# A change to a kernel

A Trainium2 kernel in raw Bass for eight cores. Each change is traced through the code before it is run; then its result is given, and at the end why.

## The inputs

From the reference program:

~~~python
D_MODEL = 1024
BATCH = 16
SEQ = 2048
DEPTH = 2
GRID_W = 64
CTX_LEN = 256
N_EVEN = (DEPTH + 1) // 2
N_ODD = DEPTH // 2
A_WIDTH = D_MODEL // 2
DIFF_HEADS = 4
DIFF_DH = 64
DIFF_VDIM = 2 * DIFF_DH
DIFF_QK = DIFF_HEADS * 2 * DIFF_DH
B_WIDTH = DIFF_HEADS * DIFF_VDIM
EVEN_IN = 3 * A_WIDTH + 2 * DIFF_QK + B_WIDTH
EVEN_MIX = A_WIDTH + B_WIDTH
C_WIDTH = D_MODEL // 2
C_GROUPS = 4
C_GROUP_DIM = C_WIDTH // C_GROUPS
NA_HEADS = 8
NA_DH = 64
D_WIDTH = NA_HEADS * NA_DH
ODD_IN = C_WIDTH + 3 * D_WIDTH
ODD_MIX = C_WIDTH + D_WIDTH
NA_KR_MAX = 8
NA_KC = 16
D_FF = 2816
N_EXPERTS = 8
TOP_K = 2
D_FF_EXPERT = 3584
ROPE_THETA = 10000.0
LN_EPS = 1e-5
RMS_EPS = 1e-5
Q_BLOCK = 128
NEG_INF = -1e30
DEEPNORM_ALPHA = (2 * DEPTH) ** 0.25
DEEPNORM_BETA = (8 * DEPTH) ** -0.25
kernel_name = 'hybrid_diffusion_conv_diffattn_fnet_natten_moe'
def setup_inputs(seed: int = 0) -> dict:
    key = jax.random.key(seed)
    ks = jax.random.split(key, 32)
    d = D_MODEL
    beta = DEEPNORM_BETA
    def nrm(k, shape, scale):
        return jax.random.normal(k, shape, jnp.float32) * scale
    return {
        'x': nrm(ks[0], (BATCH, SEQ, d), 1.0),
        'c': nrm(ks[1], (BATCH, d), 1.0),
        'ctx': nrm(ks[2], (BATCH, CTX_LEN, d), 1.0),
        'c_ctx': nrm(ks[3], (d,), 1.0),
        'w_mod': nrm(ks[4], (DEPTH, d, 6 * d), d ** -0.5),
        'b_mod': nrm(ks[5], (DEPTH, 6 * d), 0.02),
        'ln_g': 1.0 + nrm(ks[6], (DEPTH, 2, d), 0.02),
        'ln_b': nrm(ks[7], (DEPTH, 2, d), 0.02),
        'e_w_in': nrm(ks[8], (N_EVEN, d, EVEN_IN), d ** -0.5),
        'e_conv': nrm(ks[9], (N_EVEN, 3, A_WIDTH), 3 ** -0.5),
        'e_lam_q1': nrm(ks[10], (N_EVEN, DIFF_DH), 0.1),
        'e_lam_k1': nrm(ks[11], (N_EVEN, DIFF_DH), 0.1),
        'e_lam_q2': nrm(ks[12], (N_EVEN, DIFF_DH), 0.1),
        'e_lam_k2': nrm(ks[13], (N_EVEN, DIFF_DH), 0.1),
        'e_subln_g': 1.0 + nrm(ks[14], (N_EVEN, DIFF_VDIM), 0.02),
        'e_w_o': nrm(ks[15], (N_EVEN, EVEN_MIX, d), beta * EVEN_MIX ** -0.5),
        'e_ffn_gate': nrm(ks[16], (N_EVEN, d, D_FF), d ** -0.5),
        'e_ffn_up': nrm(ks[17], (N_EVEN, d, D_FF), d ** -0.5),
        'e_ffn_down': nrm(ks[18], (N_EVEN, D_FF, d), beta * D_FF ** -0.5),
        'o_w_in': nrm(ks[19], (N_ODD, d, ODD_IN), d ** -0.5),
        'o_rpb': nrm(ks[20], (N_ODD, NA_HEADS, 2 * NA_KR_MAX - 1, 2 * NA_KC - 1), 0.1),
        'o_w_o': nrm(ks[21], (N_ODD, ODD_MIX, d), beta * ODD_MIX ** -0.5),
        'o_router': nrm(ks[22], (N_ODD, d, N_EXPERTS), d ** -0.5),
        'o_exp_gate': nrm(ks[23], (N_ODD, N_EXPERTS, d, D_FF_EXPERT), d ** -0.5),
        'o_exp_up': nrm(ks[24], (N_ODD, N_EXPERTS, d, D_FF_EXPERT), d ** -0.5),
        'o_exp_down': nrm(ks[25], (N_ODD, N_EXPERTS, D_FF_EXPERT, d), beta * D_FF_EXPERT ** -0.5),
    }
~~~

## The kernel

This version passes the check below. Parts that the changes do not touch are left out, as marked.

~~~python
import contextlib
import itertools
import math
import numpy as np
import ml_dtypes
import concourse.bass as bass
import concourse.mybir as mybir
from concourse.ap import AP
from concourse.bass_utils import run_bass_kernel_spmd
F32 = mybir.dt.float32
BF16 = mybir.dt.bfloat16
I32 = mybir.dt.int32
# ... lines 13 to 26 left out
LAM_INIT0 = 0.8 - 0.6 * math.exp(-0.3 * 0)
D_FF = 2816
N_EXP = 8
D_FFE = 3584
GRID_W = 64
CHE = D_FFE // 128
NGRP = CHE // 4
TM = 512
MAXROW = 4096 + TM
class Sched:
    ENGS = ("pe", "act", "dve", "pool", "sp")
    def __init__(self, nc):
# ... lines 39 to 51 stand in the diff
    def end_capture(self):
        c = self.ops
        self.ops = self._stack.pop()
        return c
    def extend_interleaved(self, lists):
        n = max(len(l) for l in lists)
        for i in range(n):
            for l in lists:
                if i < len(l):
                    self.ops.append(l[i])
    def barrier(self, fn):
        self.ops.append(dict(eng="dve", fn=fn, reads=(), writes=(), dma=False, semkey=None,
                             barrier=True))
    def run(self):
        nc = self.nc
        ops = self.ops
        n = len(ops)
# ... lines 69 to 76 left out
        for i, o in enumerate(ops):
            if not o["dma"] and not o["barrier"]:
                last_any[o["eng"]] = i
            if o["barrier"]:
                keep = set(last_on_eng.values()) | set(dma_since_barrier)
                if last_barrier is not None:
# ... lines 83 to 101 left out
            for w in wr:
                if w in last_w:
                    d.add((last_w[w], "waw"))
                for q in readers.get(w, ()):
# ... lines 106 to 112 left out
            for (j, kind) in d:
                if j == i:
                    continue
                pj = ops[j]
# ... lines 117 to 119 left out
                if pj["eng"] == o["eng"]:
                    if o["eng"] == "pe":
# ... lines 122 to 125 left out
            if o.get("pace") in last_any:
                keep.add(last_any[o["pace"]])
            if o.get("free"):
# ... lines 129 to 132 left out
            if last_barrier is not None:
# ... lines 134 to 137 left out
            else:
                last_on_eng[o["eng"]] = i
        needed = [False] * n
        for i in range(n):
            for j in deps[i]:
                needed[j] = True
        sig = [None] * n
        cnt = {}
        for i, o in enumerate(ops):
            if o["dma"]:
                key = ("dma", o["semkey"])
                cnt[key] = cnt.get(key, 0) + 16
                sig[i] = (key, cnt[key], 16)
            elif needed[i]:
# ... lines 152 to 157 stand in the diff
        for i, o in enumerate(ops):
            e = o["eng"]
            w = {}
            for j in deps[i]:
                key, val, _ = sig[j]
                if val > w.get(key, 0):
                    w[key] = val
            for key, val in w.items():
                if key[0] == "dma" and issued.get(key, 0) > val and not (o["dma"] and ("dma", o["semkey"]) == key):
                    print("SCHED WARNING: partial DMA-sem wait", key, val, issued[key], "op", i, o["eng"])
            if o["dma"]:
                issued[("dma", o["semkey"])] = sig[i][1]
            wl = []
            for key, val in w.items():
                if waited[e].get(key, 0) >= val:
                    continue
                waited[e][key] = val
                wl.append((key, val))
            streams[e].append((i, wl))
        with contextlib.ExitStack() as st:
            sems = {}
            for s in sig:
                if s is not None and s[0] not in sems:
                    sems[s[0]] = st.enter_context(nc.semaphore("s%d" % len(sems)))
            self.n_sems = len(sems)
            block = st.enter_context(nc.Block())
            def make(engname):
                def emit(eng, items, mode):
                    for (i, wl) in items:
# ... lines 187 to 193 stand in the diff
                        inst = fn(eng) if fn is not None else eng.nop()
# ... lines 195 to 215 stand in the diff
            block.vector(make("dve"))
            block.gpsimd(make("pool"))
            block.sync(make("sp"))
def host_consts():
    c = {}
    c["ident"] = np.eye(128, dtype=np.float32).astype(ml_dtypes.bfloat16)
    c["ones"] = np.ones((128, 128), dtype=np.float32).astype(ml_dtypes.bfloat16)
    t = np.arange(L, dtype=np.int32)
    row = (t // GRID_W).astype(np.float32)
    col = (t % GRID_W).astype(np.float32)
    nf = 16
    inv = (np.float32(10000.0) ** (-np.arange(nf, dtype=np.float32) / np.float32(nf))).astype(np.float32)
# ... lines 228 to 247 left out
    vi = vf[:, 3:12, :].copy()
# ... lines 249 to 253 left out
CONST_DT = dict(ident=BF16, ones=BF16, ropec=BF16, ropes=BF16, dft_cl=BF16, dft_sl=BF16,
                dft_cc=BF16, dft_sc=BF16, namask=F32, trist=BF16)
W_SHAPES = dict(
# ... lines 257 to 264 left out
class K:
    def __init__(self, NB=2, stop=None, dumps=()):
# ... lines 267 to 272 left out
        self.S = Sched(nc)
# ... lines 274 to 278 left out
        for k, shp in W_SHAPES.items():
            T[k] = nc.dram_tensor(k, list(shp), F32, kind="ExternalInput")
        T["wgu"] = nc.dram_tensor("wgu", [N_EXP * NGRP, 128, 8192], F32, kind="ExternalInput")
        T["wdn"] = nc.dram_tensor("wdn", [N_EXP * 2, 128, CHE * 512], F32, kind="ExternalInput")
        T["wgub"] = nc.dram_tensor("wgub", [N_EXP * NGRP * 128 * 16384], U8, kind="Internal")
        T["wdnb"] = nc.dram_tensor("wdnb", [N_EXP * 2 * 128 * CHE * 1024], U8, kind="Internal")
        self.NTM = (NB * L * 2 - N_EXP) // TM + N_EXP
        T["hs"] = nc.dram_tensor("hs", [N_EXP * MAXROW * D * 2], U8, kind="Internal")
        T["ys"] = nc.dram_tensor("ys", [self.NTM * TM, D], F32, kind="Internal")
# ... lines 288 to 296 left out
        for k, v in hc.items():
# ... lines 298 to 322 left out
    def dump(self, name, ap, shape, dt, reads):
# ... lines 324 to 327 left out
        self.S.dma("sp", lambda e, t=t, ap=ap: e.dma_start(out=t.ap(), in_=ap), reads=reads,
                   writes=[("dbg", name)], semkey=("dbg", name))
        self.final_reads.append(("dbg", name))
    def phase_barrier(self):
        bt = self.bar_tile
        self.S.barrier(lambda e: e.memset(bt[:, 0:1], 0.0))
    def build(self):
        nc = self.nc
        S = self.S
        self.final_reads = []
        with contextlib.ExitStack() as st:
# ... lines 339 to 341 left out
            self.psum = st.enter_context(nc.psum_tensor("psum", [128, 8, 512], F32))
            self.ident = st.enter_context(nc.sbuf_tensor("ident_sb", [128, 128], BF16))
            self.ones = st.enter_context(nc.sbuf_tensor("ones_sb", [128, 128], BF16))
            self.bar_tile = st.enter_context(nc.sbuf_tensor("bar", [128, 4], F32))
            self.small = st.enter_context(nc.sbuf_tensor("small", [128, 64], F32))
            NG = self.NB * 4
# ... lines 348 to 367 left out
            self.iot = st.enter_context(nc.sbuf_tensor("iot", [128, 32], F32))
# ... lines 369 to 371 left out
            S.dma("sp", lambda e: e.dma_start(out=self.ident[:], in_=T["ident"].ap()), writes=["ident"], semkey="c_ident")
            S.dma("sp", lambda e: e.dma_start(out=self.ones[:], in_=T["ones"].ap()), writes=["ones"], semkey="c_ones")
            S.dma("sp", lambda e: e.dma_start(out=self.trist[:], in_=T["trist"].ap()), writes=["trist"], semkey="c_trist")
            self.phase_mod()
            self.moe_init()
            for b in range(self.NB):
                if self.stop == "mod":
                    break
                self.layer0(b)
                if self.stop and self.stop.startswith("l0"):
                    continue
                self.layer1(b)
            if not self.stop:
                self.moe()
# ... lines 386 to 391 stand in the diff
    def mod_list(self, i, ngs, offs, obm, omo, bank):
        S, T, R = self.S, self.T, self.R
        ps = self.psum
        nw = len(offs)
        wm = [self.view(o, (8, 512), F32) for o in offs]
        bms = [self.view(obm + j * 2048, (512,), F32) for j in range(2)]
        mos = [self.view(omo + j * 2048, (512,), F32) for j in range(2)]
        def load(n):
            ng, k = ngs[n], n % nw
            wsrc = T["w_mod"].ap()[i].rearrange("(k p) n -> p k n", p=128)[:, :, ng * 512:(ng + 1) * 512]
            S.dma("sp", lambda e: e.dma_start(out=wm[k], in_=wsrc), writes=[("wm", k)], semkey=("wm", k))
        def bload(n):
            ng, k = ngs[n], n % 2
            S.dma("sp", lambda e: e.dma_start(out=bms[k][0:R, :], in_=flat_ap(T["b_mod"], i * 6144 + ng * 512, [[0, R], [1, 512]])),
                  writes=[("bmod", k)], semkey=("bmod", k))
        def group(n):
            ng, w, bm, mo, k2 = ngs[n], wm[n % nw], bms[n % 2], mos[n % 2], n % 2
            def mm(e):
# ... lines 410 to 412 left out
            S.op("pe", mm, reads=["scT", ("wm", n % nw)], writes=[("ps", bank)])
            S.op("dve", lambda e: e.tensor_tensor(out=mo[0:R, :], in0=ps[0:R, bank, :], in1=bm[0:R, :], op=ALU.add),
                 reads=[("ps", bank), ("bmod", k2)], writes=[("mo", k2)])
            if ng // 2 in (1, 4):
                S.op("dve", lambda e: e.tensor_scalar(out=mo[0:R, :], in0=mo[0:R, :], scalar1=1.0, scalar2=None, op0=ALU.add),
                     reads=[("mo", k2)], writes=[("mo", k2)])
# ... lines 419 to 422 left out
            S.dma("sp", lambda e: e.dma_start(out=T["modv"].ap()[i][:, ng * 512:(ng + 1) * 512], in_=mo[0:R, :]),
                  reads=[("mo", k2)], writes=[("modv", i, ng)], semkey=("modv", k2))
# ... lines 425 to 436 left out
    def phase_mod(self):
        S, T, R, NB = self.S, self.T, self.R, self.NB
# ... lines 439 to 441 left out
        for r in range(R):
# ... lines 443 to 446 left out
            S.dma("sp", lambda e, src=src, r=r: e.dma_start(out=cT[:, :, r:r + 1], in_=src,
# ... lines 448 to 452 left out
        S.ops.extend(ml[0])
        sm = self.small
        lq = self.view(1024, (4, 64), F32)
        for n_, nm in enumerate(("e_lam_q1", "e_lam_k1", "e_lam_q2", "e_lam_k2")):
            S.dma("sp", lambda e, n_=n_, nm=nm: e.dma_start(out=lq[0:1, n_, :], in_=T[nm].ap()),
                  writes=[("lq", n_)], semkey=("lq", n_))
        junk = self.view(2048, (64,), F32)
        for h_ in range(2):
            S.op("dve", lambda e, h_=h_: e.tensor_tensor(out=junk[0:1, :], in0=lq[0:1, 2 * h_, :], in1=lq[0:1, 2 * h_ + 1, :], op=ALU.mult),
                 reads=[("lq", 2 * h_), ("lq", 2 * h_ + 1)], writes=["junk"])
            S.op("dve", lambda e, h_=h_: e.reduce_sum(out=sm[0:1, h_:h_ + 1], in_=junk[0:1, :], axis=AX.X),
                 reads=["junk"], writes=[("sm", h_)])
# ... lines 465 to 470 left out
        S.dma("sp", lambda e: e.dma_start(out=T["lamd"].ap()[0:1, 0:1], in_=sm[0:1, 5:6]),
              reads=[("sm", 5)], writes=["lamd"], semkey="lamd")
        S.dma("sp", lambda e: e.dma_start(out=sm[:, 8:9], in_=flat_ap(T["lamd"], 0, [[0, 128], [1, 1]])),
              reads=["lamd"], writes=["neglam"], semkey="neglam")
        S.dma("sp", lambda e: e.dma_start(out=sm[:, 10:11], in_=flat_ap(T["e_subln_g"], 0, [[1, 128], [1, 1]])),
# ... lines 476 to 478 left out
        for l in ml[1:]:
            S.ops.extend(l)
        self.dump("small", sm[:, :], (128, 64), F32, ["gsc", "neglam"])
    def bc_load(self, slot_ap, key, layer, row, j):
        T = self.T
        src = flat_ap(T["modv"], (layer * self.R + row) * 6144 + j * 1024, [[0, 128], [1, 1024]])
        self.S.dma("sp", lambda e: e.dma_start(out=slot_ap, in_=src), reads=[("modv", layer, 2 * j), ("modv", layer, 2 * j + 1)],
                   writes=[key], semkey=key)
    def bc_load_ln(self, slot_ap, key, name, layer, s):
        T = self.T
        src = flat_ap(T[name], (layer * 2 + s) * 1024, [[0, 128], [1, 1024]])
        self.S.dma("sp", lambda e: e.dma_start(out=slot_ap, in_=src), writes=[key], semkey=key)
    def modulate_transpose(self, xt, xkey, sc, sckey, sh, shkey, tmp, tmpkey, hb, hbkey, t, banks, h32=None, h32key=None):
        S = self.S
        ps = self.psum
        S.op("dve", lambda e: e.tensor_tensor(out=tmp, in0=xt, in1=sc, op=ALU.mult),
             reads=[xkey, sckey], writes=[tmpkey])
        if h32 is None:
            S.op("dve", lambda e: e.tensor_tensor(out=hb, in0=tmp, in1=sh, op=ALU.add),
                 reads=[tmpkey, shkey], writes=[hbkey])
        else:
            S.op("dve", lambda e: e.tensor_tensor(out=h32, in0=tmp, in1=sh, op=ALU.add),
                 reads=[tmpkey, shkey], writes=[h32key])
            S.op("act", lambda e: e.copy(out=hb, in_=h32), reads=[h32key], writes=[hbkey])
        for half in range(2):
            bank = banks[half]
            def tr(e, half=half, bank=bank):
                for kk in range(4):
                    k = half * 4 + kk
                    ins = e.matmul(ps[:, bank, kk * 128:(kk + 1) * 128], hb[:, k * 128:(k + 1) * 128],
                                   self.ident[:, :], start=True, stop=True)
                return ins
# ... lines 511 to 518 left out
        S = self.S
# ... lines 520 to 537 left out
        if val not in self._eps:
# ... lines 539 to 572 left out
def _tm_tile(self, b, layer, t, mode, wr_b=None, wo=None):
    S, T = self.S, self.T
    ps = self.psum
# ... lines 576 to 586 left out
    S.dma("sp", lambda e: e.dma_start(out=X, in_=src), reads=rk, writes=[kX], semkey=kX)
# ... lines 588 to 641 left out
    for half in range(2):
        bank = min(2 * r + half, 2) if (mode == "s3" and layer == 0) else 2 * r + half
        def tr(e, half=half, bank=bank):
            for kk in range(4):
                k = half * 4 + kk
                ins = e.matmul(ps[:, bank, kk * 128:(kk + 1) * 128], hb[:, k * 128:(k + 1) * 128], self.ident[:, :], start=True, stop=True)
            return ins
# ... lines 649 to 655 left out
def _tm_phase(self, b, layer, mode, wr_b=None, wo=None):
    S = self.S
# ... lines 658 to 686 left out
    S = self.S
# ... lines 688 to 701 left out
    S = self.S
# ... lines 703 to 715 left out
def _precast(self, n):
    S, T = self.S, self.T
    ngu = N_EXP * NGRP
    nd = N_EXP * 2
    for _ in range(n):
# ... lines 721 to 724 left out
        if i >= nd:
            i -= nd
            S.dma("pool", lambda e, i=i: e.dma_start(out=T["wgub"].ap().bitcast(BF16)[i * 1048576:(i + 1) * 1048576].rearrange("(a b) -> a b", b=2048),
                                                     in_=T["wgu"].ap()[i].rearrange("p (a b) -> (p a) b", b=2048)),
                  writes=[("wgub", i)], semkey="pc", free=True, pace="pe")
        else:
            j = i
            S.dma("pool", lambda e, j=j: e.dma_start(out=T["wdnb"].ap().bitcast(BF16)[j * (CHE * 65536):(j + 1) * (CHE * 65536)].rearrange("(a b) -> a b", b=1792),
                                                     in_=T["wdn"].ap()[j].rearrange("p (a b) -> (p a) b", b=1792)),
                  writes=[("wdnb", j)], semkey="pc", free=True, pace="pe")
K.precast = _precast
def _proj_fm(self, wst, wkeys, t0, size, bank):
    ps = self.psum
    def mm(e):
# ... lines 739 to 745 left out
    S = self.S
# ... lines 747 to 774 left out
def _l0_proj(self, b):
    S, T = self.S, self.T
    ps = self.psum
# ... lines 778 to 803 left out
    S.dma("sp", lambda e: e.dma_start(out=ropec, in_=T["ropec"].ap()), writes=["ropec"], semkey="ropec")
    S.dma("sp", lambda e: e.dma_start(out=ropes, in_=T["ropes"].ap()), writes=["ropes"], semkey="ropes")
    for c0 in (0, 257, 258, 2307):
        S.op("dve", lambda e, c0=c0: e.memset(ubuf[:, c0:c0 + 1], 0.0), writes=[("upad", c0)])
    def wload(dst, key, t0, n):
        S.dma("pool", lambda e: e.dma_start(out=dst.rearrange("p t k c -> p t (k c)"), in_=wt[t0:t0 + n].rearrange("t p f -> p t f")),
              writes=[key], semkey=key)
# ... lines 811 to 814 left out
        bank = t % 4
# ... lines 816 to 825 left out
    def proj(w, wkey, which, t0, size, bank):
        def mm(e):
# ... lines 828 to 835 left out
    def q_unit(hd, ti):
        t0, size = TOK_TILES[ti]
        w, wk = wqk[hd % 2], ("wqk", hd % 2)
# ... lines 839 to 848 left out
        for i, (bk, tab, tk) in enumerate(((bA, co, "ropec"), (bA, si, "ropes"), (bB, si, "ropes"), (bB, co, "ropec"))):
# ... lines 850 to 869 left out
    def c_conv(j, ti):
        t0, size = TOK_TILES[ti]
        w, wk = wcv[j % 2], ("wcv", j % 2)
# ... lines 873 to 886 left out
    def c_unit(j, ti):
        t0, size = TOK_TILES[ti]
        w, wk = wcv[j % 2], ("wcv", j % 2)
# ... lines 890 to 926 left out
def _l0_attn(self, b):
    S, T = self.S, self.T
    ps = self.psum
# ... lines 930 to 977 left out
    def front(n):
# ... lines 979 to 989 left out
        def mm(e):
# ... lines 991 to 1013 left out
    def rest(n):
        kind, g, kb = seq[n]
        for fn in events.pop(n, ()):
# ... lines 1017 to 1023 left out
        def mm(e):
# ... lines 1025 to 1069 left out
    en = [0]
# ... lines 1071 to 1092 left out
    S, T = self.S, self.T
    ps = self.psum
# ... lines 1095 to 1131 left out
def _router_tile(self, h32, hkey, wr_b, lt, junk, junkkey, r):
    S = self.S
    ps = self.psum
# ... lines 1135 to 1139 left out
    for half in range(2):
        bank = 4 + 2 * r + half
        def trl(e, half=half, bank=bank):
# ... lines 1143 to 1151 left out
    def mml(e):
        n_ = 0
# ... lines 1154 to 1163 left out
def _moe_init(self):
    S = self.S
    S.op("dve", lambda e: e.memset(self.rmask[:, :, :], 1.0), writes=["rmask"])
    S.op("dve", lambda e: e.memset(self.rmask[:, :, 0:1], 0.0), reads=["rmask"], writes=["rmask"])
    for e_ in range(N_EXP):
        S.op("dve", lambda e, e_=e_: e.memset(self.ebase[:, e_:e_ + 1], float(e_ * MAXROW)), writes=[("ebase", e_)])
    S.op("dve", lambda e: e.tensor_copy(out=self.rpos[:, :], in_=self.ebase[:, :]),
         reads=[("ebase", e_) for e_ in range(N_EXP)], writes=["rpos"])
    for i in range(32):
        S.op("dve", lambda e, i=i: e.memset(self.iot[:, i:i + 1], float(i)), writes=[("iot", i)])
    S.op("dve", lambda e: e.memset(self.zt[:, :], 0.0), writes=["zfill"])
def _pad_rows(self):
    S, T = self.S, self.T
    ps = self.psum
# ... lines 1178 to 1182 left out
    for j in range(4):
        S.op("dve", lambda e, j=j: e.tensor_scalar(out=pu[:, j, :], in0=pf, scalar1=float(j * 128), scalar2=None, op0=ALU.add), reads=["rpad"], writes=[("rpu", j)])
# ... lines 1185 to 1193 left out
def _route_group(self, b, g):
    S, T = self.S, self.T
    ps = self.psum
# ... lines 1197 to 1250 left out
def _moe_table(self):
    S = self.S
# ... lines 1253 to 1260 left out
    S.op("dve", lambda e: e.tensor_scalar(out=n, in0=n, scalar1=float(TM - 1), scalar2=None, op0=ALU.add), reads=["mt", "mcnt"], writes=["mt"])
    S.op("dve", lambda e: e.tensor_copy(out=ti[:, 0, 0:8], in_=n), reads=["mt"], writes=["mti"])
    S.op("dve", lambda e: e.tensor_scalar(out=ti[:, 0, 8:16], in0=ti[:, 0, 0:8], scalar1=int(math.log2(TM)), scalar2=None, op0=ALU.arith_shift_right),
# ... lines 1264 to 1268 left out
    S.op("dve", lambda e: e.tensor_tensor(out=f[:, :, :], in0=self.iot[:, :].unsqueeze(1).to_broadcast([128, 8, 32]),
                                          in1=_bcast_last(end, 32), op=ALU.is_ge), reads=["mt"], writes=["mtf"])
    ex, rw = g_[:, 1, :], g_[:, 2, :]
    S.op("dve", lambda e: e.tensor_reduce(out=ex, in_=f[:, :, :].rearrange("p e i -> p i e"), axis=AX.X, op=ALU.add), reads=["mtf"], writes=["mex"])
    S.op("dve", lambda e: e.tensor_scalar(out=ex, in0=ex, scalar1=float(N_EXP - 1), scalar2=None, op0=ALU.min), reads=["mex"], writes=["mex"])
    h_ = self.view(0, (8, 32), F32)
    S.op("dve", lambda e: e.tensor_tensor(out=h_[:, :, :], in0=f[:, :, :], in1=_bcast_last(dcn, 32), op=ALU.mult), reads=["mtf", "mdc"], writes=["mth"])
    S.op("dve", lambda e: e.tensor_tensor(out=f[:, 0:7, :], in0=f[:, 0:7, :], in1=_bcast_last(n[:, 0:7], 32), op=ALU.mult), reads=["mtf", "mt"], writes=["mtf"])
    S.op("dve", lambda e: e.tensor_reduce(out=rw, in_=f[:, 0:7, :].rearrange("p e i -> p i e"), axis=AX.X, op=ALU.add), reads=["mtf"], writes=["mrw"])
    S.op("dve", lambda e: e.tensor_tensor(out=rw, in0=self.iot[:, :], in1=rw, op=ALU.subtract), reads=["mrw"], writes=["mrw"])
    md = g_[:, 3, :]
    S.op("dve", lambda e: e.tensor_reduce(out=md, in_=h_[:, :, :].rearrange("p e i -> p i e"), axis=AX.X, op=ALU.add), reads=["mth"], writes=["mtv"])
    S.op("dve", lambda e: e.tensor_scalar(out=md, in0=md, scalar1=cnt[:, 0:1], scalar2=None, op0=ALU.add), reads=["mtv", "mcnt"], writes=["mtv"])
    S.op("dve", lambda e: e.scalar_tensor_tensor(out=md, in0=rw, scalar=-float(TM), in1=md, op0=ALU.mult, op1=ALU.add), reads=["mrw", "mtv"], writes=["mtv"])
# ... lines 1283 to 1288 stand in the diff
    v = g_[:, 3, :]
    def emit(slot, src, srck, mul, add):
        S.op("dve", lambda e: e.tensor_scalar(out=v, in0=src, scalar1=float(mul), scalar2=float(add), op0=ALU.mult, op1=ALU.add),
             reads=[srck], writes=["mtv"])
        S.op("dve", lambda e: e.tensor_copy(out=ti[:, slot, :], in_=v), reads=["mtv"], writes=[("mtt", slot)])
    for gr in range(NGRP):
        emit(1 + gr, ex, "mex", NGRP * 128 * 16384, gr * 128 * 16384)
    for n_ in range(2):
        emit(8 + n_, ex, "mex", 2 * 128 * CHE * 1024, n_ * 128 * CHE * 1024)
    nz, zz = h_[:, 2, :], h_[:, 3, :]
    S.op("dve", lambda e: e.tensor_scalar(out=nz, in0=h_[:, 0, :], scalar1=1.0, scalar2=None, op0=ALU.min), reads=["mth"], writes=["mnz"])
    S.op("dve", lambda e: e.tensor_scalar(out=zz, in0=nz, scalar1=-1.0, scalar2=1.0, op0=ALU.mult, op1=ALU.add), reads=["mnz"], writes=["mzz"])
# ... lines 1301 to 1303 left out
    emit(10, rw, "mrw", D * 2, 0)
    dl = g_[:, 1, 8:16]
    S.op("dve", lambda e: e.tensor_tensor(out=dl, in0=end, in1=n, op=ALU.subtract), reads=["mt", "mex"] + [("mtt", 8 + n_) for n_ in range(2)], writes=["mdl"])
    S.op("dve", lambda e: e.scalar_tensor_tensor(out=dl, in0=dl, scalar=float(TM), in1=self.ebase[:, :], op0=ALU.mult, op1=ALU.subtract),
# ... lines 1308 to 1316 left out
    for e_ in range(N_EXP):
        S.op("dve", lambda e, e_=e_: e.tensor_scalar(out=sf[:, 2 * NS:3 * NS], in0=sf[:, 0:NS], scalar1=float(e_ * MAXROW), scalar2=dd[:, e_:e_ + 1],
                                                     op0=ALU.is_ge, op1=ALU.mult), reads=["msf", "mdd"], writes=["mst"])
# ... lines 1320 to 1323 left out
def _moe(self):
    S, T = self.S, self.T
    ps = self.psum
# ... lines 1327 to 1330 left out
    NTM = self.NTM
    o = 0
    hid = self.view(o, (CHE, 512), BF16)
    o += CHE * 1024
    hT = [self.view(o + i * 8192, (8, 512), BF16) for i in range(2)]
# ... lines 1336 to 1338 left out
    wd = [self.view(o + i * CHE * 1024, (CHE, 512), BF16) for i in range(2)]
    o += 2 * CHE * 1024
# ... lines 1341 to 1347 left out
    hg = [hflat[:, 8192 + i * 4096:8192 + (i + 1) * 4096].rearrange("p (s d) -> p s d", s=4) for i in range(2)]
    uid = [0]
    def dyn(e, slot, i, tens, nbytes, fn):
        uid[0] += 1
        with e.register("dyn%d" % uid[0]) as r:
            e.reg_load(r, self.mti[0:1, slot, i:i + 1])
            v = e.snap(r, donate=True, min_val=0, max_val=tens.shape[0] - nbytes)
            return fn(tens.ap()[bass.ds(v, nbytes)])
    pck = [("wgub", i) for i in range(N_EXP * NGRP)] + [("wdnb", j) for j in range(N_EXP * 2)]
    hsk = [("hs", G, k, t) for G in range(self.NB * 4) for k in range(2) for t in range(4)]
    def loads_g(i, gr):
        w = wg[(i * NGRP + gr) % 3]
        S.dma("sp", lambda e: dyn(e, 1 + gr, i, T["wgub"], 128 * 16384, lambda a: e.dma_start(
            out=w.rearrange("p a b c -> p (a b c)").bitcast(U8), in_=a.rearrange("(p f) -> p f", p=128))),
              tile=i, reads=[("mtt", 1 + gr), ("mtt", 15)] + pck, writes=[("mwg", (i * NGRP + gr) % 3)], semkey=("mwg", (i * NGRP + gr) % 3))
    def loads_d(i, n_):
        S.dma("sp", lambda e: dyn(e, 8 + n_, i, T["wdnb"], 128 * CHE * 1024, lambda a: e.dma_start(
            out=wd[n_].rearrange("p a b -> p (a b)").bitcast(U8), in_=a.rearrange("(p f) -> p f", p=128))),
              tile=i, reads=[("mtt", 8 + n_), ("mtt", 15)] + pck, writes=[("mwd", n_)], semkey=("mwd", n_))
    def load_h(i):
# ... lines 1368 to 1388 stand in the diff
        for c4 in range(4):
            c = gr * 4 + c4
            pr = c % 2
            for which, bank in ((0, pr), (1, 2 + pr)):
                def mk(N, which=which, bank=bank, c4=c4):
                    def mm(e):
                        for k in range(8):
# ... lines 1396 to 1425 stand in the diff
    for s_ in range(4):
        S.op("dve", lambda e, s_=s_: e.memset(yo[s_], 0.0), writes=[("myo", s_, 0), ("myo", s_, 1)])
    for eg in ("pe", "act", "dve", "sp"):
        S.op(eg, lambda e: e.nop(), reads=md)
    load_h(0)
    for gr in range(3):
# ... lines 1432 to 1438 stand in the diff
                load_h(i + 1)
            gateup(i, gr)
# ... lines 1441 to 1448 stand in the diff
                loads_d(i + 1, n_)
    self.ysk = [("ys", i, s_) for i in range(NTM) for s_ in range(4)]
K.moe = _moe
def _combine(self):
    S, T = self.S, self.T
    self.phase_barrier()
    NBUF = 6
    o = 0
    bcs = []
    for i in range(2 + self.NB):
        bcs.append(self.view(o, (1024,), F32))
# ... lines 1460 to 1470 left out
    def loads(n):
# ... lines 1472 to 1475 left out
        S.dma("sp", lambda e: e.dma_start(out=X, in_=T["xres"].ap()[b, 256 + lt * 128:256 + (lt + 1) * 128, :]), writes=[("cX", r)], semkey=("cX", r))
# ... lines 1477 to 1480 left out
    def comp(n):
# ... lines 1482 to 1506 left out
        S.dma("sp", lambda e: e.dma_start(out=T["out"].ap()[b, lt * 128:(lt + 1) * 128, :], in_=Z), reads=[("cZ", r)], writes=[("out", b, lt)],
              semkey=("cout", r))
        self.final_reads.append(("out", b, lt))
    N = len(tiles)
# ... lines 1511 to 1524 left out
def _ffn_l0(self, b):
    S, T = self.S, self.T
    ps = self.psum
# ... lines 1528 to 1534 left out
    wg = [take(8192, (2, 8, 256), BF16) for _ in range(4)]
    wd = [take(11264, (11, 512), BF16) for _ in range(4)]
    hid = take(NCF * 1024, (NCF, 512), BF16)
    bcs = [take(4096, (1024,), F32) for _ in range(8)]
    X = [take(4096, (1024,), F32) for _ in range(2)]
    Y = [take(4096, (1024,), F32) for _ in range(2)]
    W = [take(4096, (1024,), F32) for _ in range(2)]
    hb = [take(2048, (1024,), BF16) for _ in range(2)]
    sg = [take(1024, (512,), BF16) for _ in range(2)]
    assert o <= self.ARENA_BYTES, o
    NG = NCF // 2
    fk = [("wfgub", i) for i in range(NG)] + [("wfdb", q) for q in range(4)]
    def loads_g(n):
        T_, gr = n // NG, n % NG
# ... lines 1549 to 1551 left out
        S.dma("sp", lambda e: e.dma_start(out=w.rearrange("p a b c -> p (a b c)"), in_=T["wfgub"].ap()[gr]),
              reads=fk, writes=[("fwg", n % 4)], semkey=("fwg", n % 4))
    def loads_d(T_, q):
        if T_ >= len(TOK_TILES):
            return
        S.dma("sp", lambda e: e.dma_start(out=wd[q].rearrange("p a b -> p (a b)"), in_=T["wfdb"].ap()[q]),
# ... lines 1558 to 1584 left out
    def xload(t):
        src = T["xres"].ap()[b, t * 128:(t + 1) * 128, :]
        S.dma("sp", lambda e: e.dma_start(out=X[t % 2], in_=src), writes=[("fX", t % 2)], semkey=("fX", t % 2))
    def tail(t, bo):
# ... lines 1589 to 1620 left out
        def segE():
            for half in range(2):
                bank = 6 + half
                def tr(e, half=half, bank=bank):
                    for kk in range(4):
                        k = half * 4 + kk
                        ins = e.matmul(ps[:, bank, kk * 128:(kk + 1) * 128], h[:, k * 128:(k + 1) * 128], self.ident[:, :], start=True, stop=True)
                    return ins
# ... lines 1629 to 1640 left out
    for ti, (t0, size) in enumerate(TOK_TILES):
        bo = 2 if ti == 0 else 5
        for c in range(NCF):
            w, wk = wg[gn % 4], ("fwg", gn % 4)
            pr = c % 2
            cc = (c % 2) * 128
            for which, bank in ((0, pr), (1, 2 + pr)):
                def mm(e, which=which, bank=bank, w=w, cc=cc, t0=t0, size=size):
# ... lines 1649 to 1659 left out
        for s_ in range(size // 128):
# ... lines 1661 to 1682 left out
def _precast_ffn(self, n):
    S, T = self.S, self.T
    for _ in range(n):
# ... lines 1686 to 1689 left out
        if i < NCF // 2:
            S.dma("pool", lambda e, i=i: e.dma_start(out=T["wfgub"].ap()[i].rearrange("p (a b) -> (p a) b", b=2048),
                                                     in_=T["wfgu"].ap()[i].rearrange("p (a b) -> (p a) b", b=2048)),
                  writes=[("wfgub", i)], semkey="pf", free=True, pace="pe")
        else:
            q = i - NCF // 2
            S.dma("pool", lambda e, q=q: e.dma_start(out=T["wfdb"].ap()[q].rearrange("p (a b) -> (p a) b", b=1408),
                                                     in_=T["wfd"].ap()[q].rearrange("p (a b) -> (p a) b", b=1408)),
                  writes=[("wfdb", q)], semkey="pf", free=True, pace="pe")
# ... lines 1699 to 1713 left out
def _s2_l1(self, b):
    S, T = self.S, self.T
    ps = self.psum
# ... lines 1717 to 1731 left out
    S.dma("sp", lambda e: e.dma_start(out=ccs[:, 0, :], in_=T["dft_cc"].ap()), writes=[("ccs", 0)], semkey=("ccs", 0))
    S.dma("sp", lambda e: e.dma_start(out=ccs[:, 1, :], in_=T["dft_sc"].ap()), writes=[("ccs", 1)], semkey=("ccs", 1))
# ... lines 1734 to 1806 left out
def _na_l1(self, b):
    S, T = self.S, self.T
    ps = self.psum
# ... lines 1810 to 1830 left out
    S.dma("sp", lambda e: e.dma_start(out=msk, in_=T["namask"].ap()), writes=["msk"], semkey="namask")
# ... lines 1832 to 1840 left out
        bank = t % 8
# ... lines 1842 to 1850 left out
    for j in range(4):
        for nm, dst, base, tiles in (("q", qf, 4, LAT_TILES), ("k", kf, 8, TOK_TILES)):
            w = wq[wn[0] % 4]
            wk = ("wq", wn[0] % 4)
            wn[0] += 1
            S.dma("pool", lambda e, w=w, base=base, j=j: e.dma_start(out=w.rearrange("p k c -> p (k c)"), in_=w1[base + j]), writes=[wk], semkey=wk)
# ... lines 1857 to 1862 left out
    def tables(j):
        tb = j % 2
        S.dma("sp", lambda e: e.dma_start(out=raw, in_=T["rpbt"].ap()[2 * j:2 * j + 2].rearrange("h p f -> p h f")), writes=["raw"], semkey="raw")
# ... lines 1866 to 1884 left out
    def front(n):
        u = units[n]
        sb = 2 * (n % 2)
        N = u["nr"] * 64
# ... lines 1889 to 1893 left out
        def mm(e):
# ... lines 1895 to 1898 left out
    def mid(n):
        u = units[n]
        sb = 2 * (n % 2)
        N = u["nr"] * 64
# ... lines 1903 to 1925 left out
    def out(n):
        u = units[n]
        es = n % 4
        N = u["nr"] * 64
# ... lines 1930 to 1933 left out
        def mm(e):
# ... lines 1935 to 1998 left out
        for half in range(2):
# ... lines 2000 to 2032 left out
~~~

## The check

Each version is built for the chip and then run in the instruction-level simulator with its race detector on. The run must end, and the outputs must be finite and agree with the reference within bounds. A version can fail by a data race, a semaphore race, a deadlock, NaN or inf, wrong values, a read of memory that it has not written, or a refusal by the build. The simulator fills memory that was never written with NaN and refuses most reads of bytes that still belong to an earlier tile.

## Change 1, to the kernel above

~~~diff
--- before.py
+++ after.py
@@ -39,13 +39,13 @@
         self.nc = nc
         self.ops = []
         self._stack = []
-    def op(self, eng, fn, reads=(), writes=(), tile=None, half=None, none=None):
+    def op(self, eng, fn, reads=(), writes=(), tile=None, alts=None):
         self.ops.append(dict(eng=eng, fn=fn, reads=tuple(reads), writes=tuple(writes),
-                             dma=False, semkey=None, barrier=False, tile=tile, half=half, none=none))
+                             dma=False, semkey=None, barrier=False, tile=tile, alts=alts))
     def dma(self, queue, fn, reads=(), writes=(), semkey=None, free=False, tile=None, pace=None):
         assert semkey is not None
         self.ops.append(dict(eng=queue, fn=fn, reads=tuple(reads), writes=tuple(writes),
-                             dma=True, semkey=semkey, barrier=False, free=free, tile=tile, half=fn, none=None, pace=pace))
+                             dma=True, semkey=semkey, barrier=False, free=free, tile=tile, alts=(fn, fn), pace=pace))
     def capture(self):
         self._stack.append(self.ops)
         self.ops = []
@@ -152,6 +152,17 @@
                 key = ("eng", o["eng"])
                 cnt[key] = cnt.get(key, 0) + 1
                 sig[i] = (key, cnt[key], 1)
+        before = {}
+        first = {}
+        sigop = {(x[0], x[1]): i for i, x in enumerate(sig) if x is not None}
+        top = {}
+        for i, o in enumerate(ops):
+            t = o.get("tile")
+            if t is not None and not o["dma"] and t not in before:
+                before[t] = dict(top)
+                first[t] = i
+            if sig[i] is not None and not o["dma"]:
+                top[sig[i][0]] = sig[i][1]
         streams = {e: [] for e in self.ENGS}
         waited = {e: {} for e in self.ENGS}
         issued = {}
@@ -187,7 +198,7 @@
                         for key, val in wl:
                             eng.wait_ge(sems[key], val)
                         o = ops[i]
-                        fn = o["fn"] if mode == 2 else (o["half"] if mode == 1 else o["none"])
+                        fn = o["fn"] if mode == 3 else (o["alts"][mode - 1] if mode else None)
                         s = sig[i]
                         if fn is None and s is None:
                             continue
@@ -195,21 +206,45 @@
                         if s is not None:
                             assert inst is not None, "op %d returned no instruction" % i
                             inst.then_inc(sems[s[0]], s[2])
+                def bulk(eng, items, tile):
+                    pre = dict(before[tile])
+                    for _, wl in items:
+                        for key, val in wl:
+                            if key[0] == "dma" and sigop[(key, val)] < first[tile]:
+                                pre[key] = max(val, pre.get(key, 0))
+                    for key, val in pre.items():
+                        eng.wait_ge(sems[key], val)
+                    ns = sum(1 for i, _ in items if sig[i] is not None)
+                    if ns:
+                        self.tick(engname, eng).then_inc(sems[("eng", engname)], ns)
+                    post = {}
+                    for _, wl in items:
+                        for key, val in wl:
+                            post[key] = max(val, post.get(key, 0))
+                    for key, val in post.items():
+                        if val > pre.get(key, 0) and key != ("eng", engname):
+                            eng.wait_ge(sems[key], val)
                 def body(eng):
                     for n_, (tile, grp) in enumerate(itertools.groupby(streams[engname], key=lambda x: ops[x[0]].get("tile"))):
                         items = list(grp)
                         if tile is None:
-                            emit(eng, items, 2)
+                            emit(eng, items, 3)
                             continue
                         with eng.register("md_%s_%d" % (engname, n_)) as r:
                             eng.reg_load(r, self.mode_ap(tile))
-                            with eng.If_eq(r, 2):
-                                emit(eng, items, 2)
+                            with eng.If_eq(r, 3):
+                                emit(eng, items, 3)
                             with eng.Else():
-                                with eng.If_eq(r, 1):
-                                    emit(eng, items, 1)
+                                with eng.If_eq(r, 2):
+                                    emit(eng, items, 2)
                                 with eng.Else():
-                                    emit(eng, items, 0)
+                                    with eng.If_eq(r, 1):
+                                        emit(eng, items, 1)
+                                    with eng.Else():
+                                        if engname == "sp":
+                                            emit(eng, items, 0)
+                                        else:
+                                            bulk(eng, items, tile)
                 return body
             block.tensor(make("pe"))
             block.scalar(make("act"))
@@ -386,6 +421,14 @@
                 self.combine()
             self.phase_barrier()
             S.op("sp", lambda e: e.nop(), reads=self.final_reads)
+            bt = self.bar_tile
+            def tick(en, e):
+                if en == "pe":
+                    return e.matmul(self.psum[:, 7, 0:1], self.ident[:, :], self.ident[:, 0:1], start=True, stop=True)
+                if en == "act":
+                    return e.copy(out=bt[:, 1:2], in_=self.iot[:, 1:2])
+                return e.memset(bt[:, 2:3], 0.0)
+            S.tick = tick
             S.mode_ap = lambda i: self.mti[0:1, 15, i:i + 1]
             S.run()
         return nc
@@ -1283,6 +1326,8 @@
     S.op("dve", lambda e: e.tensor_scalar(out=h_[:, 0, :], in0=md, scalar1=0.5, scalar2=None, op0=ALU.is_ge), reads=["mtv", "mth"], writes=["mth"])
     S.op("dve", lambda e: e.tensor_scalar(out=h_[:, 1, :], in0=md, scalar1=float(TM // 2) + 0.5, scalar2=None, op0=ALU.is_ge), reads=["mtv", "mth"], writes=["mth"])
     S.op("dve", lambda e: e.tensor_tensor(out=h_[:, 0, :], in0=h_[:, 0, :], in1=h_[:, 1, :], op=ALU.add), reads=["mth"], writes=["mth"])
+    S.op("dve", lambda e: e.tensor_scalar(out=h_[:, 1, :], in0=md, scalar1=float(TM * 3 // 4) + 0.5, scalar2=None, op0=ALU.is_ge), reads=["mtv", "mth"], writes=["mth"])
+    S.op("dve", lambda e: e.tensor_tensor(out=h_[:, 0, :], in0=h_[:, 0, :], in1=h_[:, 1, :], op=ALU.add), reads=["mth"], writes=["mth"])
     S.op("dve", lambda e: e.tensor_copy(out=ti[:, 15, :], in_=h_[:, 0, :]), reads=["mth"], writes=[("mtt", 15)])
     S.op("dve", lambda e: e.tensor_scalar(out=rw, in0=rw, scalar1=float((MAXROW - TM) // TM), scalar2=float(TM), op0=ALU.min, op1=ALU.mult), reads=["mrw"], writes=["mrw"])
     S.op("dve", lambda e: e.scalar_tensor_tensor(out=rw, in0=ex, scalar=float(MAXROW), in1=rw, op0=ALU.mult, op1=ALU.add), reads=["mrw", "mex"], writes=["mrw"])
@@ -1368,21 +1413,20 @@
         S.dma("pool", lambda e: dyn(e, 10, i, T["hs"], TM * D * 2, lambda a: e.dma_start(
             out=hg[i % 2][:, :, :].bitcast(U8), in_=a.rearrange("(s p d) -> p s d", p=128, d=2 * D))),
               reads=[("mtt", 10)] + hsk + self.padk, writes=[("mhg", i % 2)], semkey=("mhg", i % 2))
-    def trans(i):
-        for k2 in range(8):
-            bank = 6 + k2 % 2
-            def tr(e, k2=k2, bank=bank):
-                for s_ in range(4):
-                    ins = e.matmul(ps[:, bank, s_ * 128:(s_ + 1) * 128], hg[i % 2][:, s_, k2 * 128:(k2 + 1) * 128], self.ident[:, :], start=True, stop=True)
-                return ins
-            S.op("pe", tr, reads=[("mhg", i % 2), "ident"], writes=[("ps", bank)])
-            if k2 % 2 == 0:
-                S.op("act", lambda e, k2=k2, bank=bank: e.copy(out=hT[i % 2][:, k2, :], in_=ps[:, bank, :]), reads=[("ps", bank)], writes=[("mhT", i % 2, k2)])
-            else:
-                S.op("dve", lambda e, k2=k2, bank=bank: e.tensor_copy(out=hT[i % 2][:, k2, :], in_=ps[:, bank, :]), reads=[("ps", bank)], writes=[("mhT", i % 2, k2)])
+    def trans(i, k2, tile=None):
+        bank = 6 + k2 % 2
+        def tr(e):
+            for s_ in range(4):
+                ins = e.matmul(ps[:, bank, s_ * 128:(s_ + 1) * 128], hg[i % 2][:, s_, k2 * 128:(k2 + 1) * 128], self.ident[:, :], start=True, stop=True)
+            return ins
+        S.op("pe", tr, reads=[("mhg", i % 2), "ident"], writes=[("ps", bank)], tile=tile, alts=(tr, tr))
+        if k2 % 2 == 0:
+            f = lambda e: e.copy(out=hT[i % 2][:, k2, :], in_=ps[:, bank, :])
+            S.op("act", f, reads=[("ps", bank)], writes=[("mhT", i % 2, k2)], tile=tile, alts=(f, f))
+        else:
+            f = lambda e: e.tensor_copy(out=hT[i % 2][:, k2, :], in_=ps[:, bank, :])
+            S.op("dve", f, reads=[("ps", bank)], writes=[("mhT", i % 2, k2)], tile=tile, alts=(f, f))
     md = [("mtt", 15)]
-    def tick(bank):
-        return lambda e: e.matmul(ps[:, bank, 0:1], self.ident[:, :], self.ident[:, 0:1], start=True, stop=True)
     def gateup(i, gr):
         w = wg[(i * NGRP + gr) % 3]
         wk = ("mwg", (i * NGRP + gr) % 3)
@@ -1396,30 +1440,35 @@
                             ins = e.matmul(ps[:, bank, 0:N], w[:, which, k, c4 * 128:(c4 + 1) * 128], hT[i % 2][:, k, 0:N], start=(k == 0), stop=(k == 7))
                         return ins
                     return mm
-                S.op("pe", mk(512), reads=[wk] + md + [("mhT", i % 2, k) for k in range(8)], writes=[("ps", bank)], tile=i, half=mk(256), none=tick(bank))
+                S.op("pe", mk(512), reads=[wk] + md + [("mhT", i % 2, k) for k in range(8)], writes=[("ps", bank)], tile=i, alts=(mk(256), mk(384)))
             def ms(N, pr=pr):
                 return lambda e: e.activation(out=sg[pr][:, 0:N], in_=ps[:, pr, 0:N], func=AF.Silu)
             def mh(N, pr=pr, c=c):
                 return lambda e: e.tensor_tensor(out=hid[:, c, 0:N], in0=ps[:, 2 + pr, 0:N], in1=sg[pr][:, 0:N], op=ALU.mult)
-            S.op("act", ms(512), reads=[("ps", pr)] + md, writes=[("msg", pr)], tile=i, half=ms(256), none=ms(1))
-            S.op("dve", mh(512), reads=[("ps", 2 + pr), ("msg", pr)] + md, writes=[("mhid", c)], tile=i, half=mh(256), none=mh(1))
+            S.op("act", ms(512), reads=[("ps", pr)] + md, writes=[("msg", pr)], tile=i, alts=(ms(256), ms(384)))
+            if gr >= 5 and i + 1 < NTM:
+                trans(i + 1, (gr - 5) * 4 + c4, i)
+            S.op("dve", mh(512), reads=[("ps", 2 + pr), ("msg", pr)] + md, writes=[("mhid", c)], tile=i, alts=(mh(256), mh(384)))
     def down(i, n_):
         for s_ in range(4):
             bank = 4 + s_ % 2
+            def tk(e, bank=bank):
+                return e.matmul(ps[:, bank, 0:1], self.ident[:, :], self.ident[:, 0:1], start=True, stop=True)
             def mm(e, s_=s_, bank=bank):
                 for c in range(CHE):
                     ins = e.matmul(ps[:, bank, :], hid[:, c, s_ * 128:(s_ + 1) * 128], wd[n_][:, c, :], start=(c == 0), stop=(c == CHE - 1))
                 return ins
-            S.op("pe", mm, reads=[("mwd", n_)] + md + [("mhid", c) for c in range(CHE)], writes=[("ps", bank)], tile=i, half=mm if s_ < 2 else tick(bank), none=tick(bank))
+            S.op("pe", mm, reads=[("mwd", n_)] + md + [("mhid", c) for c in range(CHE)], writes=[("ps", bank)], tile=i,
+                 alts=(mm if s_ < 2 else tk, mm if s_ < 3 else tk))
             y = yo[s_][:, n_ * 512:(n_ + 1) * 512]
             if s_ % 2 == 0:
                 f = lambda e, y=y, bank=bank: e.copy(out=y, in_=ps[:, bank, :])
                 f1 = lambda e, y=y, bank=bank: e.copy(out=y[:, 0:1], in_=ps[:, bank, 0:1])
-                S.op("act", f, reads=[("ps", bank)] + md, writes=[("myo", s_, n_)], tile=i, half=f if s_ < 2 else f1, none=f1)
+                S.op("act", f, reads=[("ps", bank)] + md, writes=[("myo", s_, n_)], tile=i, alts=(f if s_ < 2 else f1, f))
             else:
                 f = lambda e, y=y, bank=bank: e.tensor_copy(out=y, in_=ps[:, bank, :])
                 f1 = lambda e, y=y, bank=bank: e.tensor_copy(out=y[:, 0:1], in_=ps[:, bank, 0:1])
-                S.op("dve", f, reads=[("ps", bank)] + md, writes=[("myo", s_, n_)], tile=i, half=f if s_ < 2 else f1, none=f1)
+                S.op("dve", f, reads=[("ps", bank)] + md, writes=[("myo", s_, n_)], tile=i, alts=(f if s_ < 2 else f1, f if s_ < 3 else f1))
             if n_ == 1:
                 S.dma("pool", lambda e, s_=s_: e.dma_start(out=T["ys"].ap()[i * TM + s_ * 128:i * TM + (s_ + 1) * 128, :], in_=yo[s_]),
                       reads=[("myo", s_, 0), ("myo", s_, 1)], writes=[("ys", i, s_)], semkey=("myo", s_))
@@ -1432,7 +1481,8 @@
         loads_g(0, gr)
     loads_d(0, 0)
     loads_d(0, 1)
-    trans(0)
+    for k2 in range(8):
+        trans(0, k2)
     for i in range(NTM):
         for gr in range(NGRP):
             if gr == 2 and i + 1 < NTM:
@@ -1441,8 +1491,6 @@
             nx = i * NGRP + gr + 3
             if nx < NTM * NGRP:
                 loads_g(nx // NGRP, nx % NGRP)
-        if i + 1 < NTM:
-            trans(i + 1)
         for n_ in range(2):
             down(i, n_)
             if i + 1 < NTM:
~~~

### Trace

1. The hunks in order.
   - `op`/`dma`: `half`/`none` become `alts`.
   - `run`: new tables `before`, `first`, `sigop`, `top`.
   - `emit`: mode 3 means full, 1 and 2 index `alts`, 0 means None.
   - New `bulk`, and a fourth branch in `body`.
   - `build`: `S.tick` writes PSUM bank 7 column 0, `bt[:, 1:2]` or `bt[:, 2:3]`.
   - `_moe_table`: a third threshold in slot 15.
   - `trans` is split by `k2`, carries a tile, and moves into `gateup` for gr 5 and 6.
   - `gateup`/`down`: 256- and 384-row variants.
   - `_moe`: the prologue loops `trans(0, k2)`, and the old call before `down` goes.

2. Mode value. `md` holds the expert's rows left from the tile on. The thresholds are 0.5, 256.5 and 384.5. Rows 256 give 1, rows 257 to 384 give 2, rows 385 and more give 3, and none gives 0. `h_[:, 1, :]` is rewritten after it was added, under key "mth", and `md` is overwritten through `v` only later. The following `nz` is min(h,1), which is still 0 or 1 when h reaches 3.

3. Mode 2 coverage. Gate, up, silu and product run over 384 columns. `down` runs `mm` for s_ 0, 1, 2, which read hid columns up to 383. For s_=3, `tk` writes column 0 of bank 5, and `f1` on DVE reads exactly that column. In mode 1, s_ 2 and 3 use `tk` and `f1`. The stale rest of `yo` is finite, because `yo` is memset before the loop. No column is read unwritten.

4. Are transposes lost in mode 0? `trans(i + 1, ..., i)` is skipped when tile i is empty. Tiles per expert are (n+511)>>9, so every tile below the total holds at least one row. For tail tiles `ex` is capped at 7 and `rw` counts on past that expert's tiles, so `md` is at most 0. Empty tiles therefore form one tail, and a skipped transpose only serves another empty tile. The last filled tile still transposes in full, and the first filled one is served by the untiled prologue.

5. The moved transposes in real modes. gr=5 gives k2 0..3 and gr=6 gives 4..7, so all eight are made. `load_h(i + 1)` is recorded at gr=2, before gr=5. hT[(i+1)%2] was last read by tile i-1. Banks are gate 0/1, up 2/3, down 4/5, transposes 6/7, and each access carries its ("ps", bank) key. The copies are recorded before `mh`, but list order and recorded dependencies agree, so no cycle arises. The definition of `hflat` is left out; the earlier load into `hg` at gr=2 is unchanged, and hT gets its keys as before.

6. Grouping. With transposes tiled, PE, ACT and DVE have one contiguous group per tile. For i=0, SP issues loads_g gr 3..6 of tile 0, then gr 0..2 of tile 1, then loads_d of tile 1; its groups stay by tile too. SP never enters `bulk`: in mode 0 it still waits and issues nops that add 16 each.

7. Counts in `bulk`. On PE a non-final tile has 56 + 8 + 8 = 72 ops, on DVE 28 + 4 + 4 = 36. `ns` counts exactly those with a signal, so the semaphore ends at the value the plan expects. Could an increment above 1 on a compute instruction be refused? The Trainium skill's overview says compute semaphores go by 1. Yet the printed emitter already puts `then_inc(..., 16)` on `eng.nop()` for skipped loads. That shows a larger amount is encodable on a non-DMA instruction, though not on a matmul. A small doubt is left.

8. Is the early tick safe against the previous real tile? `before[i]` is taken at the first compute op of tile i and holds every engine's last signalled value, its own included. Thus PE cannot tick until ACT and DVE finished tile i-1, and the bank-7 copy of k2=7 is signalled because gateup reads mhT. Two successive ticks on one engine write the same bytes, but the second waits for the first through its own semaphore. The Trainium skill's VectorE page warns that the automatic DRAIN after each DVE op is not a data-visibility fence, and here a real wait stands.

9. Deadlock in `bulk`? The pre waits name only operations recorded before `first[tile]`, DMA ones filtered by `sigop[(key, val)] < first[tile]`. The tick follows with no wait on the same tile. Post waits for mwg, mwd and mhg come after the tick, so SP's nops, which wait on PE counts of this tile, can proceed. All keys in `wl` come from `sig`, so the `sigop` lookup finds them. No cycle.

10. Does the early tick free a buffer too soon? In empty tile i, PE ticks for trans(i+1) before load_h(i+1) has landed. Later load_h(i+3) writes the same hg slot and waits on that count. Its write also gets `d.add((last_w[w], "waw"))` against load_h(i+1). The filter at lines 117 to 119 is left out, but the warning's exemption for a DMA waiting on its own key shows that such waits occur. The two loads are then ordered, and the semaphore is not filled out of turn. The same holds for mwg and mwd slots, whose empty-tile entries are nops.

11. `yo` stores in empty tiles. Pool's ys(i, s_) waits for ACT or DVE counts given by the tick. No bulk code writes `yo`, and the wait on the earlier ("myo", s_) store is kept as a pre wait because that store precedes `first[i]`. Two stores on one semaphore are therefore not in flight together.

12. Tick operands. PE reads `ident`, loaded at the start, and writes fp32 PSUM. ACT copies `iot[:, 1:2]`, memset in `_moe_init` by DVE; ACT's nop waits on mtt 15, a later DVE result. `bt` columns 1 and 2 have one writer each, and the barrier uses column 0. All are legal operands.

13. After the last tile, skipped own-engine waits could matter. `combine` opens with `phase_barrier`, which keeps the last op of each engine and all DMAs; its PE value is reached only when the tick completes, so bank 7 is settled.

14. Weighing: no fault was followed to a failure. The riskiest access is the bank-7 tick with its batched increment, closed by `before[tile]` and the waits at the top of `bulk`. The left-over doubt is the large increment on a matmul and the unseen dependency filter. The forecast is a pass.

Verdict before the run: it passes the check (chance of passing: 81 in 100).

### Result

The version passed the check.

## Why change 1 passed

A near version failed with a semaphore race:

~~~text
SemaphoreRace: Activation (I-84684) waits for semaphore $209 s109 >= 304, which can be met by Pool (I-104897) (incremented it to 304) and also by Pool (I-104909) (incremented it to 320): on hardware the wait may pass after either.
~~~

From that version to this one:

~~~diff
--- before.py
+++ after.py
@@ -154,4 +154,6 @@
                 sig[i] = (key, cnt[key], 1)
         before = {}
+        first = {}
+        sigop = {(x[0], x[1]): i for i, x in enumerate(sig) if x is not None}
         top = {}
         for i, o in enumerate(ops):
@@ -159,4 +161,5 @@
             if t is not None and not o["dma"] and t not in before:
                 before[t] = dict(top)
+                first[t] = i
             if sig[i] is not None and not o["dma"]:
                 top[sig[i][0]] = sig[i][1]
@@ -205,5 +208,10 @@
                             inst.then_inc(sems[s[0]], s[2])
                 def bulk(eng, items, tile):
-                    for key, val in before[tile].items():
+                    pre = dict(before[tile])
+                    for _, wl in items:
+                        for key, val in wl:
+                            if key[0] == "dma" and sigop[(key, val)] < first[tile]:
+                                pre[key] = max(val, pre.get(key, 0))
+                    for key, val in pre.items():
                         eng.wait_ge(sems[key], val)
                     ns = sum(1 for i, _ in items if sig[i] is not None)
@@ -215,5 +223,5 @@
                             post[key] = max(val, post.get(key, 0))
                     for key, val in post.items():
-                        if val > before[tile].get(key, 0) and key != ("eng", engname):
+                        if val > pre.get(key, 0) and key != ("eng", engname):
                             eng.wait_ge(sems[key], val)
                 def body(eng):
~~~

The fragile place is an empty tile's `bulk` on ACT or DVE. Its one tick adds `ns`, the whole tile's count, and so lets Pool issue this tile's `ys` store, which reads `("myo", s_, 0)` and adds 16 to `("myo", s_)`. The same engine must also wait for the previous tile's store on that semaphore.

The near version took only `before[tile]`, which holds no DMA counts, ahead of the tick. The DMA wait came after it, when the next store was already free to run. Hence the message: Activation waits for 304 while Pool can bring 304 and then 320. These are the 19th and 20th increments of 16, likely the stores of tiles 18 and 19. The message does not name the key; `("myo", s_)` is the Pool DMA semaphore that the printed tiled ACT code waits on.

Now `sigop[(key, val)] < first[tile]` picks such older DMA signals, and they are awaited before the tick. The next store needs the tick, so for this semaphore the wait passes before 320 can come. The deciding rule is behind the message: an increment that a wait did not count must be ordered after that wait or after the increments that it counted, and here the one to 320 was ordered after neither. The Trainium skill's DMA page also warns about two DMAs in flight sharing one semaphore.

The trace in hindsight. The forecast was right. Step 11 decided it: the earlier `("myo", s_)` store becomes a pre wait.

Step 9 is false in "Post waits for mwg, mwd and mhg come after the tick". Both mwd loads and the mwg loads of gr 0 to 2 are recorded before `first[tile]`, so they are pre waits; only the mwg loads of gr 3 to 6 and the mhg load come after.

The build accepted the tick's large increment, which settles step 7's doubt for the build and simulator only.

Step 10 rested on left-out lines. Its "waw" edge, if the filter keeps it, orders the second load after the first, and that is enough to make PE's late wait safe. The run reported nothing there, which proves no order for a chip.

To carry over. When skipped work is replaced by one bulk semaphore increment, check each wait left after it: the increment may release the next DMA on the very semaphore being waited for. Waits on DMAs issued before the skipped work belong ahead of the increment, unless the next DMA on that semaphore is itself ordered after them.
